# A change to a kernel

A Trainium2 kernel in raw Bass. Each change is traced through the code before it is run; then its result is given, and at the end why.

## The inputs

From the reference program:

~~~python
D_MODEL = 1024
BATCH = 1
SEQ = 1024
DEPTH = 1
DEC_BATCH = 8
DEC_SEQ = 4
PAST_LEN = 512
PAGE_SIZE = 128
MIX_WIDTH = D_MODEL
GDN_WIDTH = MIX_WIDTH // 2
GDN_HEADS = 4
GDN_DK = GDN_WIDTH // GDN_HEADS
GDN_DV = GDN_WIDTH // GDN_HEADS
GDN_CONV = 4
GDN_CHUNK = 64
DIFF_WIDTH = MIX_WIDTH - GDN_WIDTH
DIFF_HEADS = 4
DIFF_DV = DIFF_WIDTH // DIFF_HEADS
DIFF_DQK = DIFF_DV // 2
Q_BLOCK = 128
D_FF = 2816
FFN_CONV = 3
EPS = 1e-6
COL_GDN_Z = 3 * GDN_WIDTH
COL_GDN_B = 4 * GDN_WIDTH
COL_GDN_A = COL_GDN_B + GDN_HEADS
COL_DIFF = COL_GDN_A + GDN_HEADS
IN_COLS = COL_DIFF + 3 * DIFF_WIDTH
kernel_name = 'hybrid_gdn_diffattn_step'
~~~

The reference program's inputs, by name, type and shape:

~~~text
x_prompt: float32 [1, 1024, 1024]
x_sample: float32 [8, 4, 1024]
state_gdn_conv: float32 [1, 8, 3, 1536]
state_gdn_S: float32 [1, 8, 4, 128, 128]
cache_k: float32 [1, 40, 128, 4, 128]
cache_v: float32 [1, 40, 128, 4, 128]
page_table: int32 [8, 4]
state_ffn_conv: float32 [1, 8, 2, 5632]
attn_norm_g: float32 [1, 1024]
w_in: float32 [1, 1024, 3592]
gdn_conv_w: float32 [1, 4, 1536]
gdn_A_log: float32 [1, 4]
gdn_dt_bias: float32 [1, 4]
gdn_out_norm_g: float32 [1, 128]
diff_q_norm_g: float32 [1, 64]
diff_k_norm_g: float32 [1, 64]
diff_lambda_q1: float32 [1, 64]
diff_lambda_k1: float32 [1, 64]
diff_lambda_q2: float32 [1, 64]
diff_lambda_k2: float32 [1, 64]
diff_subln_g: float32 [1, 128]
w_out: float32 [1, 1024, 1024]
ffn_norm_g: float32 [1, 1024]
w_up: float32 [1, 1024, 5632]
ffn_conv_w: float32 [1, 3, 5632]
ffn_conv_b: float32 [1, 5632]
w_down: float32 [1, 2816, 1024]
~~~

## The kernel

This version passes the check below. Parts that the changes do not touch are left out, as marked.

~~~python
import math
from contextlib import ExitStack
import concourse.bass as bass
from concourse import mybir
F32 = mybir.dt.float32
F32R = mybir.dt.float32r
BF16 = mybir.dt.bfloat16
I32 = mybir.dt.int32
ALU = mybir.AluOpType
ACT = mybir.ActivationFunctionType
AX = mybir.AxisListType
P = 128
D = 1024
KT = D // P
SEQ = 1024
NB = 8
NL = 4
NS = NB * NL
T = SEQ + NS
NG = 3
TG = T // NG
H = 4
DH = 128
HALF = 64
# ... lines 25 to 31 left out
PAGE = 128
NPG = 4
PAST = NPG * PAGE
# ... lines 35 to 38 left out
NT = SEQ // P
CREDIT = 2
# ... lines 41 to 51 left out
def r32(ap):
    return ap.bitcast(F32)
# ... lines 54 to 57 left out
class Memory:
    def __init__(self, nc, base=16512, limit=229344):
        self.nc, self.top, self.limit, self.held = nc, base, limit, ExitStack()
    def take(self, size):
        at = (self.top + 31) // 32 * 32
        self.top = at + size
        assert self.top <= self.limit, (self.top, self.limit)
        return at
    def at(self, name, shape, dt, offset):
        return self.nc.alloc_sbuf_tensor_at(name, shape, dt, offset=offset)
    def sb(self, name, shape, dt=F32):
        return self.at(name, shape, dt, self.take(math.prod(shape[1:]) * (2 if dt == BF16 else 4)))
    def ps(self, name, shape, dt=F32):
        return self.held.enter_context(self.nc.psum_tensor(name, shape, dt))
    def free(self):
        self.held.close()
def hybrid_step(nc, i, o):
    held = []
    def sem(name):
        held.append(nc.alloc_semaphore(name=name))
        return held[-1]
# ... lines 79 to 83 left out
    x_scratch = nc.dram_tensor("x_scratch", (P, KT, T), F32, kind="Internal").ap()
# ... lines 85 to 87 left out
    keep = Memory(nc)
    c = {
        "ident": keep.sb("ident", [P, P]),
# ... lines 91 to 100 left out
    feat = keep.at("feat", [P, 5 * H, T], F32, feat_at)
    ba = keep.sb("ba", [P, NT + 1, 2 * H])
    x_split = Memory(nc, keep.top)
    x_hi = x_split.sb("x_hi", [P, KT, T], F32R)
    x_lo = x_split.sb("x_lo", [P, KT, T], F32R)
    c["free"] = x_split.top
    c["buf_at"] = (keep.limit - 4 * 4 * G_BUF) // 32 * 32
# ... lines 108 to 113 stand in the diff
    assert c["limit"] <= c["buf_at"]
    held.extend(z_out)
    phase(delta_and_attention, i, o, c, feat, ba, key_in, at_scratch, dd_scratch, z_out)
    phase(sample_stage, i, o, c, feat, ba, key_in, z_scratch)
    o_split = Memory(nc, keep.top)
# ... lines 119 to 125 stand in the diff
def project_group(nc, out, g, w_hi, w_lo, x_hi, x_lo):
    for k in range(KT):
        for i, (w, x) in enumerate(((w_hi, x_hi), (w_hi, x_lo), (w_lo, x_hi))):
# ... lines 129 to 131 left out
def norm_and_projection(nc, i, o, c, feat, ba, x_hi, x_lo, x_scratch, z_scratch, z_out, sem):
    m = Memory(nc, c["free"], c["buf_at"])
    raw = [m.sb(f"win_raw{s}", [P, KT, P]) for s in range(2)]
    w_hi = [m.sb(f"win_hi{s}", [P, KT, P], F32R) for s in range(2)]
    w_lo = [m.sb(f"win_lo{s}", [P, KT, P], F32R) for s in range(2)]
# ... lines 137 to 149 left out
    sq = [m.at(f"head_sq{s}", [P, TG], F32, scale_at + 4 * TG * s) for s in range(2)]
# ... lines 151 to 161 left out
    x_in = [flat[:, t * D:(t + 1) * D] for t in range(NT + 1)]
# ... lines 163 to 183 left out
    loaded = [sem(f"win_loaded{s}") for s in range(2)]
    split_hi, split_lo = sem("win_split_hi"), sem("win_split_lo")
    projected, evacuated = sem("win_projected"), sem("win_evacuated")
    state_put, tail_kept = sem("g_state_put"), sem("g_tail_kept")
    tap0, taps, tap_step = sem("g_tap0"), sem("g_taps"), sem("g_tap_step")
    pads = sem("g_pads")
    ba_loaded, ba_split, ba_projected, ba_kept, ba_turned, ba_put = (
        sem(f"ba_{x}") for x in ("loaded", "split", "projected", "kept", "turned", "put"))
# ... lines 192 to 237 left out
    def bank(kind, x):
# ... lines 239 to 260 left out
    with nc.Block() as block:
        @block.sync
        def _(sp):
# ... lines 264 to 273 left out
            def load(n, s, col):
                sp.wait_ge(split_lo, done(n - 2))
                sp.dma_start(raw[s][:, :, :], w[:, :, bass.ds(col, P)]).then_inc(loaded[s], 16)
# ... lines 277 to 305 left out
        def _(pool):
# ... lines 307 to 336 left out
            def square(j):
# ... lines 338 to 356 left out
                hi, lo = hi_lo(j)
# ... lines 358 to 363 left out
        def _(act):
# ... lines 365 to 399 left out
            def high(n, s):
                act.wait_ge(loaded[s], high_loaded(n, s))
                act.wait_ge(projected, done(n - 2))
                nc.scalar.activation(w_hi[s][:, :, :], raw[s][:, :, :], ACT.Copy).then_inc(split_hi, 1)
# ... lines 404 to 508 left out
        def _(dve):
# ... lines 510 to 512 left out
            def low(n, s):
                dve.wait_ge(split_hi, done(n))
                nc.vector.tensor_tensor(w_lo[s][:, :, :], raw[s][:, :, :], r32(w_hi[s][:, :, :]),
                                        ALU.subtract).then_inc(split_lo, 1)
# ... lines 517 to 523 left out
                nc.vector.tensor_scalar(diag[t % 2][0:n, 0:n], c["ident"][0:n, 0:n], rstd[0:n, t:t + 1], None, ALU.mult
                                        ).then_inc(diag_made, 1)
# ... lines 526 to 663 left out
        def _(pe):
# ... lines 665 to 692 left out
            nc.tensor.transpose(psum[0][:, 0, 0:20], rows[:, :], c["ident"][0:20, 0:20]).then_inc(rows_turned, 1)
# ... lines 694 to 757 left out
            def sum_squares(j):
# ... lines 759 to 763 left out
                summed = halves_r if e else ones_r
                hi, lo = hi_lo(j)
# ... lines 766 to 798 left out
def chunk_masks(nc, m, sem, n, name):
    up = m.sb(f"{name}_up", [n, n])
# ... lines 801 to 844 left out
def delta_and_attention(nc, i, o, c, feat, ba, key_in, at_scratch, dd_scratch, z_out, sem):
# ... lines 846 to 854 left out
    AT, PT, kbg, kdec, vb, qg = (pair_of(n, W4) for n in ("c_AT", "c_PT", "c_kbg", "c_kdec", "c_vb", "c_qg"))
    e_row = [m.sb(f"c_e_row{s}", W4) for s in range(3)]
    AT_off = m.sb("c_AT_off", W4)
    ET, u, wT, vn, S_dec = (m.sb(f"c_{n}", W4) for n in ("ET", "u", "wT", "vn", "S_dec"))
# ... lines 859 to 865 left out
    up, far, ranks_made, emit_ranks = chunk_masks(nc, m, sem, P, "c")
# ... lines 867 to 880 left out
    scored, maxed, expd, inverted, weighted, scaled, mapped = (
        sem(f"a_{n}") for n in ("scored", "maxed", "expd", "inverted", "weighted", "scaled", "mapped"))
# ... lines 883 to 893 left out
    D_kept, DT_kept, decayed, vn_ready, S_done = (sem(f"c_{n}") for n in ("D_kept", "DT_kept", "decayed", "vn_ready", "S_done"))
# ... lines 895 to 897 left out
    NC = NT
# ... lines 899 to 936 left out
    def cols(h, b, at=0):
# ... lines 938 to 956 left out
    with nc.Block() as block:
# ... lines 958 to 1083 left out
                    mm = nc.tensor.matmul(chain[0][:, h * P:(h + 1) * P], beta(n)[:, h:h + 1].to_broadcast([P, P]), c["ident"][:, :],
                                          start=True, stop=True)
# ... lines 1086 to 1103 left out
                    mm = nc.tensor.transpose(side[:, h * P:(h + 1) * P], feat[:, H + h, toks(n)], c["ident"][:, :])
# ... lines 1105 to 1112 left out
                    mm = nc.tensor.transpose(side[:, h * P:(h + 1) * P], feat[:, 2 * H + h, toks(n)], c["ident"][:, :])
# ... lines 1114 to 1225 left out
                    mm = nc.tensor.transpose(turned_ps[:, j, :], e[a % NE][0][:, b * P:(b + 1) * P], c["ident"][:, :])
# ... lines 1227 to 1290 left out
        def _(act):
# ... lines 1292 to 1335 left out
            def keep_o(n):
                act.wait_ge(o_done, n + 1)
                bank = side if n < NC - 1 else chain[0]
# ... lines 1339 to 1369 left out
        def _(dve):
# ... lines 1371 to 1432 left out
            def next_state(n):
                dve.wait_ge(S_product, n + 1)
                dve.wait_ge(decayed, n + 1)
                nc.vector.tensor_tensor(S[(n + 1) % 2][:, :, :], heads(side[:, :]), S_dec[:, :, :], ALU.add).then_inc(S_done, 1)
            def maxima(a):
                n = (units[a][1] + 1) * P
                dve.wait_ge(scored, 2 * a + 2)
# ... lines 1440 to 1488 left out
            new_values(NC - 1)
# ... lines 1490 to 1505 stand in the diff
    gb = m.sb("s_gb", [P, 2])
    eg, nbeg, dec, o_sq, o_root = (m.sb(f"s_{n}", [P, 1]) for n in ("eg", "nbeg", "dec", "o_sq", "o_root"))
# ... lines 1508 to 1514 stand in the diff
    NR = H * RW
    NK = 3
# ... lines 1517 to 1523 stand in the diff
    zero16 = m.sb("p_zero16", [P, P], BF16)
    e = [m.sb(f"p_e{t}", [P, PAST + NS]) for t in range(NBT)]
# ... lines 1526 to 1533 left out
    sign_row = m.sb("p_sign_row", [1, P])
# ... lines 1535 to 1551 stand in the diff
    bank_a, bank_b = m.ps("s_bank_a", [P, 512]), m.ps("s_bank_b", [P, 512])
    key_ps = [m.ps(f"p_key_ps{x}", [P, 512]) for x in range(2)]
# ... lines 1554 to 1556 left out
    masks_ready, rows_ready, zero_made, pe_done = (sem(f"s_{n}") for n in ("masks_ready", "rows_ready", "zero_made", "pe_done"))
    act_done, dve_done, q_rows_put, decayed = (sem(f"s_{n}") for n in ("act_done", "dve_done", "q_rows_put", "decayed"))
    PE = {n: k + 1 for k, n in enumerate("first kv_turned A AA DT w vn qS o S0 S1 S2 S3 S4 S5 S6 S7 o_turned".split())}
    SC = {n: k + 1 for k, n in enumerate("gb e_row eg ET w o_sq o o_root".split())}
    DV = {n: k + 1 for k, n in enumerate(
        "fold w_zero q_zero far own arg dec KE AT PT nbeg kbg kdec vb I_AT A I_AA DT vn spread0 spread1 "
# ... lines 1563 to 1565 left out
    made, setup_ps, setup_sb, q_put = sem("p_made"), sem("p_setup_ps"), sem("p_setup_sb"), sem("p_q_put")
    key_turned, key_kept = ([sem(f"p_{n}{x}") for x in range(2)] for n in ("key_turned", "key_kept"))
# ... lines 1568 to 1573 stand in the diff
        sem(f"o_{x}") for x in ("squared", "sq_summed", "totalled", "rooted", "inverted", "hi_done", "lo_done", "spread", "normed", "gated"))
    few_squared, few_summed, few_rooted, few_inverted, few_normed = (
        sem(f"o_few_{x}") for x in ("squared", "summed", "rooted", "inverted", "normed"))
    def mine(h):
        return slice(h * NS, (h + 1) * NS)
    AT_EROW, AT_GB, AT_ROW, AT_LATER, AT_KK, AT_KQ = 0, P, P + NS, P + 2 * NS, P + 3 * NS, P + 4 * NS
    def first_cols(at, n=NS):
# ... lines 1581 to 1600 left out
        h, half = head_and_half(x)
# ... lines 1602 to 1607 left out
    with nc.Block() as block:
        @block.sync
        def _(sp):
            sp.dma_start(state[:, :, :], i["state_gdn_S"][0].rearrange("b h k v -> k (b h) v")).then_inc(state_in, 16)
            for b in range(NK, NB):
# ... lines 1613 to 1615 left out
                if b == NK:
                    sp.dma_start(v_new[:, :], o["v_sample"].rearrange("a b l h d -> (a b l) (h d)")).then_inc(vn_in, 16)
                    sp.dma_start(z_few[:, :, :], z_scratch[:, :, SEQ:T]).then_inc(z_few_in, 16)
                    sp.dma_start(zT, z_scratch[:, :, 0:SEQ]).then_inc(z_in, 16)
            for b in range(NV, NB):
                for x in range(2):
                    sp.wait_ge(key_turned[x], 2 * b)
# ... lines 1623 to 1630 stand in the diff
                pool.memset(t[:, :], fill).then_inc(masks_ready, 1)
            pool.wait_ge(masks_ready, 3)
            for t, n, fill in ((up, NS, 0.0), (far_wide, P, NEG)):
# ... lines 1634 to 1648 left out
            nc.gpsimd.tensor_tensor(row_g[:, :, :], over(up[:, :], 1, R), over(g_gate, 2, R), ALU.mult).then_inc(rows_ready, 1)
            nc.gpsimd.tensor_tensor(row_b[:, :, :], over(c["ident"][0:NS, 0:NS], 1, R), over(b_gate, 2, R), ALU.mult
                                    ).then_inc(rows_ready, 1)
            pool.memset(zero16[:, :], 0.0).then_inc(zero_made, 1)
            pool.memset(strip[:, :], 0.0).then_inc(strip_zero, 1)
            pool.memset(o_eps[:, :], DH * EPS).then_inc(strip_zero, 1)
            pool.wait_ge(strip_zero, 2)
            pool.memset(strip[:, 1:2], 1.0).then_inc(strip_made, 1)
# ... lines 1657 to 1659 left out
            for t in range(NBT):
                for x in range(2):
                    lo = x * HALF
# ... lines 1663 to 1683 left out
            pool.wait_ge(act_done, SC["e_row"])
            pool.wait_ge(dve_done, DV["q_zero"])
            nc.gpsimd.tensor_tensor(own_tokens(q_rows[:, :, :]), q.rearrange("p h (b l) -> p h b l", b=NB),
                                    e_row[:, :, :].rearrange("p h (b l) -> p h b l", b=NB), ALU.mult).then_inc(q_rows_put, 1)
# ... lines 1688 to 1719 left out
                    nc.tensor.matmul(first_cols(AT_GB + 1, 1)[mine(h), :], c["ident"][0:NS, 0:NS], b_gate[:, h:h + 1], start=True, stop=True)
# ... lines 1721 to 1732 left out
                        mm = nc.tensor.matmul(bank_b[mine(h), x * DH:(x + 1) * DH], rows[:, h, :], c["ident"][:, :], start=True, stop=True)
# ... lines 1734 to 1737 left out
                    mm = nc.tensor.matmul(bank_a[mine(h), 0:NS], AT[mine(h), :], c["ident"][mine(h), mine(h)], start=True, stop=True)
# ... lines 1739 to 1786 left out
                nc.tensor.transpose(bank_b[:, 0:P], o_rows[:, :], c["ident"][:, :]).then_inc(pe_done, 1)
# ... lines 1788 to 1793 left out
                    nc.tensor.transpose(fresh_ps[1][:, t * NS:(t + 1) * NS], maskT[:, t, :], c["ident"][0:NS, 0:NS])
# ... lines 1795 to 1834 left out
                    nc.tensor.transpose(score[t][:, j * P:(j + 1) * P], e[t][:, j * PAGE:(j + 1) * PAGE], c["ident"][:, :])
                nc.tensor.transpose(fresh_ps[t][0:NS, 0:P], e[t][:, PAST:PAST + NS], c["ident"][:, :]).then_inc(map_turned, 1)
# ... lines 1837 to 1850 left out
                    mm = nc.tensor.transpose(fresh_ps[t][:, h * P:(h + 1) * P], out_rows[t][:, h * DH:(h + 1) * DH], c["ident"][:, :])
# ... lines 1852 to 1922 left out
        def _(act):
            nc.scalar.preload_act_table(ACT.Exp)
            def square(g, t):
# ... lines 1926 to 1928 left out
                nc.scalar.activation(sq[t % SET][:, 0:width(g)], head_out[t][:, GROUPS[g]], ACT.Square).then_inc(squared, 1)
            def keep_keys(b, first=False):
                for h in (0, 2):
                    act.wait_ge(key_turned[0], 2 * b + h // 2 + 1)
                    if b >= 2 and h == 0:
                        act.wait_ge(scored, b - 1)
                    nc.scalar.copy(keyT[b % 2][:, h, :], key_ps[0][:, :]).then_inc(key_kept[0], 1)
# ... lines 1936 to 1944 left out
            def keep_out(t):
                act.wait_ge(multiplied, t + 1)
                nc.scalar.copy(out_rows[t], score[t][:, :]).then_inc(out_kept, 1)
            def root(g):
                act.wait_ge(sq_summed, NH * (g + 1))
# ... lines 1950 to 1953 left out
            def high(g):
                act.wait_ge(inverted, g + 1)
                if g >= 2:
                    act.wait_ge(spread_done, NH * (g - 1))
                nc.scalar.copy(roots_hi[g % 2][:, 0:width(g)], roots[:, 0:width(g)]).then_inc(hi_done, 1)
            keep_keys(0, first=True)
            act.wait_ge(pe_done, PE["first"])
            nc.scalar.copy(gb[:, :], first_cols(AT_GB, 2)).then_inc(act_done, 1)
            nc.scalar.activation(e_row[:, :, :], first_cols(AT_EROW, P).rearrange("p (h t) -> p h t", h=H), ACT.Exp).then_inc(act_done, 1)
# ... lines 1963 to 1970 left out
            for b in range(NB):
# ... lines 1972 to 1976 left out
                if b == SB:
                    nc.scalar.preload_act_table(ACT.Exp)
                if b + 1 < NB:
                    keep_keys(b + 1)
                if b < 2:
                    for t in range(SET):
                        square(b + 1, t)
                    high(b)
# ... lines 1985 to 2002 stand in the diff
            keep_out(0)
            nc.scalar.preload_act_table(ACT.Sqrt)
            act.wait_ge(act_done, SC["o"])
            nc.scalar.activation(o_root[:, :], o_sq[:, :], ACT.Sqrt, bias=o_eps[:, :], scale=1.0).then_inc(act_done, 1)
# ... lines 2007 to 2009 left out
            def root_few(t):
                act.wait_ge(few_summed, t + 1)
# ... lines 2012 to 2017 stand in the diff
            root_few(1)
        @block.vector
        def _(dve):
            def keep_keys(b, spreads=None):
                for h in range(H):
                    if h % 2:
                        dve.wait_ge(key_turned[1], 2 * b + h // 2 + 1)
                        if b >= 2 and h == 1:
                            dve.wait_ge(scored, b - 1)
                        nc.vector.tensor_copy(keyT[b % 2][:, h, :], key_ps[1][:, :]).then_inc(key_kept[1], 1)
# ... lines 2028 to 2030 left out
                nc.vector.tensor_reduce(out=fold[:, :], in_=c["ident"][:, :].rearrange("p (h t) -> p t h", h=H), axis=AX.X, op=ALU.add
                                        ).then_inc(dve_done, 1)
# ... lines 2033 to 2040 left out
            def delta_first():
                dve.wait_ge(act_done, SC["e_row"])
                dve.wait_ge(dve_done, DV["far"])
                nc.vector.scalar_tensor_tensor(out=ET[:, :], in0=first_cols(AT_ROW), scalar=gb[:, 0:1], in1=far[:, :],
                                               op0=ALU.subtract, op1=ALU.add).then_inc(dve_done, 1)
# ... lines 2046 to 2054 left out
            def delta_by_token():
                dve.wait_ge(pe_done, PE["kv_turned"])
                dve.wait_ge(dve_done, DV["nbeg"])
                for out, x, scale in ((kbg, 0, nbeg[:, :]), (kdec, 0, dec[:, :]), (vb, 1, gb[:, 1:2])):
                    nc.vector.tensor_scalar(out[:, :], bank_b[:, x * DH:(x + 1) * DH], scale, None, ALU.mult).then_inc(dve_done, 1)
                nc.vector.tensor_tensor(I_AT[:, :], fold[:, :], AT[:, :], ALU.subtract).then_inc(dve_done, 1)
# ... lines 2061 to 2069 left out
            def delta_new():
                dve.wait_ge(pe_done, PE["vn"])
                nc.vector.tensor_copy(vn[:, :], bank_b[:, 0:DH]).then_inc(dve_done, 1)
# ... lines 2073 to 2134 left out
            def low(g):
                n = width(g)
                dve.wait_ge(hi_done, g + 1)
                nc.vector.tensor_tensor(roots_lo[g % 2][:, 0:n], roots[:, 0:n], r32(roots_hi[g % 2][:, 0:n]), ALU.subtract
                                        ).then_inc(lo_done, 1)
# ... lines 2140 to 2151 left out
                nc.vector.tensor_copy(spread_r[:, x * SET:(x + 1) * SET, :], over(c["ident"][:, x:P:NS], 2, [P, SET, P])
                                      ).then_inc(spread_made, 1)
# ... lines 2154 to 2195 left out
            keep_map(1)
            add_rows(0)
# ... lines 2198 to 2203 stand in the diff
def output_and_mlp(nc, i, o, c, feat, o_hi, o_lo, o_at, feat_at, x_scratch, sem):
# ... lines 2205 to 2213 stand in the diff
    rstd = m.sb("h_rstd", [P, T])
    rows = m.sb("f_rows", [NRW, Q * P])
    x_hi = m.at("h_hi", [P, KT, T], F32R, feat_at + 4 * 3 * H * T)
    low_at = [feat_at + 4 * k * T for k in range(4)] + [m.take(4 * T) for k in range(4)]
    x_lo = [m.at(f"h_lo{k}", [P, T], F32R, low_at[k]) for k in range(KT)]
    square = [m.at(f"h_square{k}", [P, T], F32, low_at[k]) for k in range(KT)]
# ... lines 2220 to 2230 left out
    y_few = m.at("y_few", [NS, D], F32, feat_at)
    up = [m.ps(f"f_up{b}", [P, 512]) for b in range(4)]
    down = [m.ps(f"f_down{b}", [P, 512]) for b in range(4)]
    w_o = i["w_out"][0].rearrange("(k p) n -> p k n", p=P)
    w_u = i["w_up"][0].rearrange("(k p) n -> p k n", p=P)
    w_d = i["w_down"][0]
# ... lines 2237 to 2243 stand in the diff
    pads, state_put, tail_kept = sem("f_pads"), sem("f_state_put"), sem("f_tail_kept")
    tap0, tap1, taps, activated = (sem(f"f_{x}") for x in ("tap0", "tap1", "taps", "activated"))
# ... lines 2246 to 2251 stand in the diff
    FIRST = NO * NG
    ND = KT * NG
    TURNS = FT // 2
# ... lines 2255 to 2264 stand in the diff
            def load(n, s, src):
                if not isinstance(n, int) or n >= 2:
                    sp.wait_ge(split_lo, done(n - 2))
                sp.dma_start(raw[s][:, :, :], src).then_inc(loaded[s], 16)
            def load_up(m_, s, p):
                load(NO + m_, s, w_u[:, :, bass.ds(p * P + s * FF, P)])
# ... lines 2271 to 2276 left out
                sp.dma_start(rows[NB * F_PAD + CF:NRW, :], i["ffn_conv_b"][:, a:b]).then_inc(rows_in, 16)
            def load_down(it):
# ... lines 2279 to 2288 stand in the diff
                load_up(k, k, 0)
# ... lines 2290 to 2299 left out
                    load_up(4 * it + k, k % 2, 2 * it + 1)
# ... lines 2301 to 2315 stand in the diff
            pool.sem_inc(tail_kept, CREDIT)
# ... lines 2317 to 2320 left out
            with pool.Fori(0, FT) as it:
                for s in range(2):
                    n, j = 2 * it + s, it + s * FT
                    pool.wait_ge(taps, done(n - 2))
# ... lines 2325 to 2327 left out
                for s in range(2):
                    n, j = 2 * it + s, it + s * FT
                    pool.wait_ge(unit_kept, RING + 1 + unit_of(n, 2))
                    nc.gpsimd.tensor_copy(tail[:, bass.ds(j, 1), 0:F_PAD], pre[s][:, SEQ:SEQ + F_PAD].unsqueeze(1))
                    nc.gpsimd.tensor_copy(tail[:, bass.ds(j, 1), F_PAD:F_TAIL].rearrange("p o (b r) -> p (o b) r", r=F_PAD),
# ... lines 2333 to 2353 stand in the diff
                nc.scalar.activation(x_hi[:, n, :], hT[:, n, :], ACT.Copy, scale=c["cols"][:, KT + n:KT + n + 1]).then_inc(h_hi_done, 1)
                if n < NO - 1:
                    high(n + 2, n % 2)
            act.wait_ge(totalled, 1)
            for g in range(NG):
                nc.scalar.activation(rstd[:, g * TG:(g + 1) * TG], down[g][:, 0:TG], ACT.Sqrt, bias=c["eps"][:, :], scale=1.0
# ... lines 2360 to 2363 left out
            def first_tap(it, k):
                m_, s, p = 4 * it + k, k % 2, 2 * it + k // 2
                j = p + s * FT
                act.wait_ge(unit_kept, RING + 1 + unit_of(m_, 2))
# ... lines 2368 to 2374 left out
            def activate(it, k):
                act.wait_ge(taps, done(4 * it + k))
                nc.scalar.activation(acc[0][:, 0:F_OUT], acc[0][:, 0:F_OUT], ACT.Silu).then_inc(activated, 1)
            def gate_high(p, x):
                act.wait_ge(gated, p + 1)
                nc.scalar.copy(g_hi[:, x, :], prod[:, :]).then_inc(gate_hi, 1)
            def turn(it, first=False, last=False):
# ... lines 2382 to 2394 left out
                if not first:
                    act.wait_ge(partial, ND * it)
                nc.scalar.copy(d_hi[:, :, :], raw_d[:, :, :]).then_inc(d_split_hi, 1)
# ... lines 2398 to 2403 left out
            first_tap(LAST, 3)
            for q in range(NTG):
                if q == 5:
                    gate_high(2 * LAST + 1, 1)
                act.wait_ge(tail_turned, q + 1)
                nc.scalar.copy(tail_tok[:, q * 4 * P:(q + 1) * 4 * P], up[2 + q % 2][0:F_TAIL, :]).then_inc(tail_rows, 1)
# ... lines 2410 to 2426 stand in the diff
                dve.wait_ge(split_hi, done(n))
                nc.vector.tensor_tensor(w_lo[s][:, :, :], raw[s][:, :, :], r32(w_hi[s][:, :, :]), ALU.subtract).then_inc(split_lo, 1)
            def residual(n, g):
# ... lines 2430 to 2436 stand in the diff
                dve.wait_ge(squared, n + 1)
# ... lines 2438 to 2442 left out
            def h_low(n):
                dve.wait_ge(h_hi_done, n + 1)
                dve.wait_ge(gathered, n + 1)
                nc.vector.scalar_tensor_tensor(out=x_lo[n][:, :], in0=hT[:, n, :], scalar=c["cols"][:, KT + n:KT + n + 1],
                                               in1=r32(x_hi[:, n, :]), op0=ALU.mult, op1=ALU.subtract).then_inc(h_lo_done, 1)
            def keep_rows(q):
# ... lines 2449 to 2461 stand in the diff
                for g in range(NG):
# ... lines 2463 to 2465 left out
                if n < NO - 1:
                    low(n + 2, n % 2)
# ... lines 2468 to 2476 left out
            def evacuate(it, u):
# ... lines 2478 to 2480 left out
                if g == 0:
                    dve.wait_ge(taps, done(m_ - 2))
# ... lines 2483 to 2489 left out
                else:
                    nc.vector.tensor_tensor(pre[s][:, F_PAD + g * TG:F_SAMPLE], ps[:, 0:TG - NS], rstd[:, g * TG:SEQ], ALU.mult)
                    nc.vector.tensor_tensor(samples(pre[s], F_SAMPLE, F_PAD, F_PAD, NL),
                                            ps[:, TG - NS:TG].rearrange("p (b l) -> p b l", b=NB),
                                            rstd[:, SEQ:T].rearrange("p (b l) -> p b l", b=NB), ALU.mult).then_inc(unit_kept, 1)
            def later_taps(it, k):
                m_, s, p = 4 * it + k, k % 2, 2 * it + k // 2
                j = p + s * FT
                for t in (1, 2):
                    dve.wait_ge(tap0 if t == 1 else tap1, (m_ + 1) if t == 1 else done(m_))
                    nc.vector.scalar_tensor_tensor(
                        out=acc[s][:, 0:F_OUT], in0=pre[s][:, t:t + F_OUT],
                        scalar=col[:, bass.ds(j, 1), NB * F_PAD + t:NB * F_PAD + t + 1].rearrange("p o r -> p (o r)"),
                        in1=acc[s][:, 0:F_OUT], op0=ALU.mult, op1=ALU.add).then_inc(tap1 if t == 1 else taps, 1)
            def gate(p):
                dve.wait_ge(activated, p + 1)
                dve.wait_ge(taps, done(2 * p + 1))
# ... lines 2507 to 2511 left out
            def gate_low(p, x):
                dve.wait_ge(gate_hi, p + 1)
                nc.vector.tensor_tensor(g_lo[:, x, :], prod[:, :], r32(g_hi[:, x, :]), ALU.subtract).then_inc(gate_lo, 1)
            def add(it, d, bank):
                dve.wait_ge(partial, ND * it + (d + 1))
                h = hT[:, d // NG, (d % NG) * TG:(d % NG + 1) * TG]
                nc.vector.tensor_tensor(h, bank[:, 0:TG], h, ALU.add).then_inc(summed, 1)
            def turn(it, first=False, last=False):
# ... lines 2520 to 2556 left out
                nc.vector.tensor_tensor(d_lo[:, :, :], raw_d[:, :, :], r32(d_hi[:, :, :]), ALU.subtract).then_inc(d_split_lo, 1)
# ... lines 2558 to 2560 left out
            with dve.Fori(1, LAST) as it:
                turn(it)
            turn(LAST, last=True)
            later_taps(LAST, 3)
            gate(2 * LAST + 1)
# ... lines 2566 to 2571 stand in the diff
                pe.wait_ge(rows_in, 48 * (q + 1))
                for j in range(Q):
                    mm = nc.tensor.transpose(down[q][:, j * NRW:(j + 1) * NRW], rows[:, j * P:(j + 1) * P], c["ident"][0:NRW, 0:NRW])
                mm.then_inc(rows_turned, 1)
# ... lines 2576 to 2583 stand in the diff
                    if k == KT - 1:
                        mm.then_inc(unit_done, 1)
            for n in range(1, NO):
                s = n % 2
                pe.wait_ge(split_lo, done(n))
                for g in range(NG):
                    u = NG * n + g
                    pe.wait_ge(unit_kept, u + 1)
                    project_group(nc, up[u % RING][:, 0:TG], g, w_hi[s], w_lo[s], o_hi, o_lo).then_inc(unit_done, 1)
                if 1 <= n < 5:
                    turn_rows(n - 1)
            pe.wait_ge(split_lo, done(NO))
# ... lines 2596 to 2602 stand in the diff
                    mm.then_inc(totalled, 1)
                pe.wait_ge(h_lo_done, k + 1)
                for g in range(NG):
                    at = slice(g * TG, (g + 1) * TG)
                    for x, (a, b) in enumerate(((w_hi, x_hi[:, k, at]), (w_hi, x_lo[k][:, at]), (w_lo, x_hi[:, k, at]))):
                        mm = nc.tensor.matmul(up[g][:, 0:TG], a[0][:, k, :], b, start=(k + x == 0), stop=(k == KT - 1 and x == 2))
                    if k == KT - 1:
                        mm.then_inc(unit_done, 1)
            def up_unit(it, u):
                k, g = u // NG, u % NG
                m_, s = 4 * it + k, k % 2
                if g == 0:
                    pe.wait_ge(split_lo, done(NO + m_))
# ... lines 2616 to 2628 left out
            def down_unit(it, d):
                pe.wait_ge(summed, ND * it + (d + 1))
                down_part(down[d % RING], d, (0, 1), True, True).then_inc(partial, 1)
# ... lines 2632 to 2648 left out
                    mm = nc.tensor.transpose(up[2 + q % 2][0:F_TAIL, j * P:(j + 1) * P], tail[:, 4 * q + j, :], c["ident"][:, :])
                mm.then_inc(tail_turned, 1)
            def turn_y(t):
                pe.wait_ge(summed, RING + ND * LAST + NG * t + NG)
                for half in range(2):
                    if t >= 1:
                        pe.wait_ge(y_kept, 2 * t + half - 1)
# ... lines 2656 to 2658 left out
                        mm = nc.tensor.transpose(up[2 + half][:, (n % 4) * P:(n % 4 + 1) * P], hT[:, t, n * P:(n + 1) * P], c["ident"][:, :])
                    mm.then_inc(y_turned, 1)
            pe.wait_ge(unit_kept, RING + FIRST + 12 * TURNS - 1)
            pe.wait_ge(summed, RING + ND * LAST)
# ... lines 2663 to 2667 left out
            pe.wait_ge(unit_kept, RING + FIRST + 12 * TURNS)
# ... lines 2669 to 2671 left out
            for d in range(ND):
                if d < 6:
                    down_part(FINAL[d], d, (1,), False, True).then_inc(partial, 1)
                else:
                    pe.wait_ge(summed, RING + ND * LAST + d - 5)
# ... lines 2677 to 2688 stand in the diff
        'w_up', 'ffn_conv_w', 'ffn_conv_b', 'w_down']
_OUTS = [('y_prompt', (1, SEQ, D)), ('y_sample', (NB, NL, D)), ('gdn_conv_prompt', (1, 1, G_PAD, 3 * GW)),
         ('gdn_S_prompt', (1, 1, H, DH, DH)), ('k_prompt', (1, 1, SEQ, H, DH)), ('v_prompt', (1, 1, SEQ, H, DH)),
         ('ffn_conv_prompt', (1, 1, F_PAD, 2 * FF)), ('gdn_conv_sample', (1, NB, G_PAD, 3 * GW)),
         ('gdn_S_sample', (1, NB, H, DH, DH)), ('k_sample', (1, NB, NL, H, DH)), ('v_sample', (1, NB, NL, H, DH)),
# ... lines 2694 to 2710 left out
~~~

## The check

Each version is built for the chip and then run in the instruction-level simulator with its race detector on. The run must end, and the outputs must be finite and agree with the reference within bounds. A version can fail by a data race, a semaphore race, a deadlock, NaN or inf, wrong values, a read of memory that it has not written, or a refusal by the build. The simulator fills memory that was never written with NaN and refuses most reads of bytes that still belong to an earlier tile. The race detector takes semaphore waits and drains, with what follows from them, as order. Queue order serves between TensorE's matmuls and transposes, except in the row-tile case below; on another engine it does not order a compute instruction's write after an earlier compute instruction's read, whatever the distance. It also counts as data races, when nothing orders them, two engines on one PSUM bank and 32-partition quadrant, reads included; two matmuls from different row tiles of one tiling mode into one bank and quadrant; and two Pool instructions in which different Q7 cores both read or both write the same 16 partitions, the cores being counted from each operand's start partition. A wait on an engine's compute instruction covers its earlier compute instructions. Most reads of SBUF or PSUM bytes last written under another tensor's name are refused, padding included.

## Change 1, to the kernel above

~~~diff
--- before.py
+++ after.py
@@ -108,6 +108,12 @@
     z_out = [nc.alloc_semaphore(name=f"z_out{s}") for s in range(2)]
     phase(norm_and_projection, i, o, c, feat, ba, x_hi, x_lo, x_scratch, z_scratch, z_out)
     c["free"] = keep.top
+    w_out = Memory(nc, keep.top + 4 * 2 * KT * T)
+    w_out_at = w_out.take(6 * 4 * KT * P)
+    c["w_raw"] = [keep.at(f"w_raw{s}", [P, KT, P], F32, w_out_at + 4 * KT * P * s) for s in range(2)]
+    c["w_hi"], c["w_lo"] = ([keep.at(f"w_{x}{s}", [P, KT, P], F32R, w_out_at + 4 * KT * P * (2 + 2 * s + (x == "lo"))) for s in range(2)]
+                            for x in ("hi", "lo"))
+    c["w_out_at"], c["w_out_end"] = w_out_at, w_out.top
     NK = 3
     c["limit"] = keep.limit - NK * 4 * NPG * GW
     key_in = [keep.at(f"p_key{s}", [P, NPG, GW], F32, c["limit"] + s * 4 * NPG * GW) for s in range(NK)]
@@ -119,7 +125,7 @@
     o_at = o_split.take(4 * 2 * KT * T)
     o_hi = o_split.at("o_hi", [P, KT, T], F32R, o_at)
     o_lo = o_split.at("o_lo", [P, KT, T], F32R, o_at + 4 * KT * T)
-    c["free"] = o_split.top
+    c["free"] = c["w_out_end"]
     phase(output_and_mlp, i, o, c, feat, o_hi, o_lo, o_at, feat_at, x_scratch)
 def ln_rows(ap):
     return ap.rearrange("a (k p) -> (a k) p", p=P)
@@ -1490,16 +1496,20 @@
             next_state(NC - 1)
     m.free()
 def sample_stage(nc, i, o, c, feat, ba, key_in, z_scratch, sem):
-    m = Memory(nc, c["free"], c["limit"])
+    m = Memory(nc, c["free"], c["w_out_at"])
+    late = Memory(nc, c["w_out_at"] + 4 * 4 * KT * P, c["limit"])
+    over_raw = Memory(nc, c["w_out_at"], c["w_out_at"] + 2 * 4 * KT * P)
+    over_split = Memory(nc, over_raw.limit, late.top)
     R = [NS, H, NS]
     WP = NS + NL
     row_g, row_b = (m.sb(f"s_{n}", R) for n in ("row_g", "row_b"))
     ET, A, AT, PT, I_AT, I_AA, fold, far = (
         m.sb(f"s_{n}", [P, NS]) for n in ("ET", "A", "AT", "PT", "I_AT", "I_AA", "fold", "far"))
     DT = m.sb("s_DT", [P, P])
-    kbg, kdec, vb, vn, o_rows = (m.sb(f"s_{n}", [P, DH]) for n in ("kbg", "kdec", "vb", "vn", "o_rows"))
-    e_row = m.sb("s_e_row", [P, H, NS])
-    w_at = m.take(4 * H * NB * WP)
+    kbg, kdec, vb, vn = (over_raw.sb(f"s_{n}", [P, DH]) for n in ("kbg", "kdec", "vb", "vn"))
+    o_rows = m.sb("s_o_rows", [P, DH])
+    e_row = over_raw.sb("s_e_row", [P, H, NS])
+    w_at = over_raw.take(4 * H * NB * WP)
     w_pad = m.at("s_w_pad", [P, H, NB * WP], F32, w_at)
     q_rows = m.sb("s_q_rows", [P, H, NB * WP])
     spread = m.at("s_spread", [P, 2, NB // 2, DH], F32, w_at)
@@ -1508,7 +1518,7 @@
     state = m.sb("s_state", [P, NB * H, DH])
     own = m.sb("s_own", [P, NB])
     up, later = (m.sb(f"s_{n}", [NS, NS]) for n in ("up", "later"))
-    far_wide = m.sb("s_far_wide", [P, P])
+    far_wide = over_raw.sb("s_far_wide", [P, P])
     NBT = 2
     SB = NB // NBT
     RW = 2 * NL
@@ -1517,7 +1527,7 @@
     NV = NB - 2
     val_wide = [m.sb(f"p_val{b}", [P, NPG, GW]) for b in range(4, NV)]
     v_new = m.sb("p_v_new", [NS, GW])
-    keyT = [m.sb(f"p_keyT{s}", [P, H, PAST]) for s in range(2)]
+    keyT = [over_split.sb("p_keyT0", [P, H, PAST]), m.sb("p_keyT1", [P, H, PAST])]
     QS = NR + RW
     q_pad = [m.sb(f"p_q{t}", [P, H * SB * QS]) for t in range(NBT)]
     q_few = [m.sb(f"p_q_few{t}", [P, H * SB * RW]) for t in range(NBT)]
@@ -1535,17 +1545,17 @@
     sign = m.sb("p_sign", [P, 1])
     NH = 2 * H
     SET = 4
-    sq = [m.sb(f"o_sq{x}", [P, TG]) for x in range(2)] + [e[x][:, 0:TG] for x in range(2)]
+    sq = [late.sb(f"o_sq{x}", [P, TG]) for x in range(2)] + [e[x][:, 0:TG] for x in range(2)]
     sq_few = [sq[t][:, 0:H * SB * NL].rearrange("p (h n) -> p h n", h=H) for t in range(NBT)]
     o_junk = sq[0][:, 0:DH]
     roots_few = [m.sb(f"o_roots_few{t}", [P, H, SB * NL]) for t in range(NBT)]
-    strip = m.sb("o_strip", [P, NS + 1])
-    spread_r = m.sb("o_spread_r", [P, NH, P], F32R)
+    strip = late.sb("o_strip", [P, NS + 1])
+    spread_r = late.sb("o_spread_r", [P, NH, P], F32R)
     o_eps = m.sb("o_eps", [P, 1])
-    z_few = m.sb("o_z_few", [P, H, NS])
-    roots = m.sb("o_roots", [P, TG])
-    roots_hi = [m.sb(f"o_roots_hi{x}", [P, TG], F32R) for x in range(2)]
-    roots_lo = [m.sb(f"o_roots_lo{x}", [P, TG], F32R) for x in range(2)]
+    z_few = late.sb("o_z_few", [P, H, NS])
+    roots = late.sb("o_roots", [P, TG])
+    roots_hi = [late.sb(f"o_roots_hi{x}", [P, TG], F32R) for x in range(2)]
+    roots_lo = [late.sb(f"o_roots_lo{x}", [P, TG], F32R) for x in range(2)]
     head_out = [feat[:, t if t < H else 2 * H + t, :] for t in range(NH)]
     zT = feat[:, 4 * H:5 * H, 0:SEQ]
     GROUPS = [slice(0, TG), slice(TG, 2 * TG), slice(2 * TG, SEQ), slice(SEQ, T)]
@@ -1568,6 +1578,7 @@
     scored, fresh_scored, masked, max_parts, maxed, expd, summed, inverse, weight, weighted, map_turned, map_kept, multiplied, out_kept, out_turned, out_added = (
         sem("p_" + n) for n in ("scored fresh_scored masked max_parts maxed expd summed inverse weight weighted map_turned "
                                 "map_kept multiplied out_kept out_turned out_added").split())
+    w_in, w_high = [sem(f"o_w_in{n}") for n in range(2)], sem("o_w_high")
     z_in, z_few_in, z_made, strip_zero, strip_made, spread_made = (
         sem(f"o_{x}") for x in ("z_in", "z_few_in", "z_made", "strip_zero", "strip_made", "spread_made"))
     squared, sq_summed, totalled, rooted, inverted, hi_done, lo_done, spread_done, normed, gated = (
@@ -1623,8 +1634,12 @@
                 for j in range(NPG):
                     sp.dma_start(key_in[(b - 1) % NK][j:PAGE:NPG, :, :], load_page(sp, i, c, "cache_v", b, j)).then_inc(v_in[b], 16)
             sp.wait_ge(dve_done, DV["S7"])
+            sp.wait_ge(decayed, H)
+            for n in range(2):
+                sp.dma_start(c["w_raw"][n][:, :, :], i["w_out"][0].rearrange("(k p) n -> p k n", p=P)[:, :, n * P:(n + 1) * P]).then_inc(w_in[n], 16)
             sp.dma_start(o["gdn_S_sample"][0].rearrange("b h k v -> k (b h) v"), state[:, :, :]).then_inc(state_out, 16)
             sp.wait_ge(state_out, 16)
+            sp.wait_ge(w_in[1], 16)
         @block.gpsimd
         def _(pool):
             for t, fill in ((up, 1.0), (far_wide, 0.0), (later, 1.0)):
@@ -1985,18 +2000,17 @@
                     for t in range(SET, NH):
                         square(b + 1, t)
                     root(b + 1)
-                if b == 2:
-                    act.wait_ge(z_in, 16)
-                    for t in range(H):
-                        nc.scalar.activation(zT[:, t, :], zT[:, t, :], ACT.Silu).then_inc(z_made, 1)
-                    act.wait_ge(z_few_in, 16)
-                    nc.scalar.activation(z_few[:, :, :], z_few[:, :, :], ACT.Silu).then_inc(z_made, 1)
                 if b == 3:
                     high(2)
                     act.wait_ge(pe_done, PE["o"])
                     act.wait_ge(sq_summed, NH * NG)
                     nc.scalar.activation(o_junk, bank_a[:, 0:DH], ACT.Square, accum_out=o_sq[:, :]).then_inc(act_done, 1)
                     nc.scalar.copy(o_rows[:, :], bank_a[:, 0:DH]).then_inc(act_done, 1)
+                    act.wait_ge(z_in, 16)
+                    for t in range(H):
+                        nc.scalar.activation(zT[:, t, :], zT[:, t, :], ACT.Silu).then_inc(z_made, 1)
+                    act.wait_ge(z_few_in, 16)
+                    nc.scalar.activation(z_few[:, :, :], z_few[:, :, :], ACT.Silu).then_inc(z_made, 1)
                 if b == SB:
                     exps(0)
             exps(1)
@@ -2012,6 +2026,9 @@
                 nc.scalar.activation(roots_few[t][:, :, :], key_ps[t][:, 0:H * SB * NL].rearrange("p (h n) -> p h n", h=H), ACT.Sqrt,
                                      bias=o_eps[:, :], scale=1.0).then_inc(few_rooted, 1)
             square_few(0)
+            act.wait_ge(w_in[0], 16)
+            act.wait_ge(scored, NB)
+            nc.scalar.copy(c["w_hi"][0][:, :, :], c["w_raw"][0][:, :, :]).then_inc(w_high, 1)
             keep_out(1)
             root_few(0)
             square_few(1)
@@ -2198,6 +2215,8 @@
             delta_norm()
             delta_gate()
             norm_few(0)
+            dve.wait_ge(w_high, 1)
+            nc.vector.tensor_tensor(c["w_lo"][0][:, :, :], c["w_raw"][0][:, :, :], r32(c["w_hi"][0][:, :, :]), ALU.subtract)
             add_rows(1)
             norm_few(1)
     m.free()
@@ -2205,9 +2224,7 @@
     m = Memory(nc, c["free"])
     hT = feat[:, H:3 * H, :]
     head_out = [feat[:, t if t < H else 2 * H + t, :] for t in range(2 * H)]
-    raw = [m.sb(f"w_raw{s}", [P, KT, P]) for s in range(2)]
-    w_hi = [m.sb(f"w_hi{s}", [P, KT, P], F32R) for s in range(2)]
-    w_lo = [m.sb(f"w_lo{s}", [P, KT, P], F32R) for s in range(2)]
+    raw, w_hi, w_lo = c["w_raw"], c["w_hi"], c["w_lo"]
     NRW = NB * F_PAD + CF + 1
     Q = 11
     col = m.sb("f_col", [P, 2 * FT, NRW])
@@ -2237,7 +2254,8 @@
     loaded = [sem(f"w_loaded{s}") for s in range(2)]
     split_hi, split_lo = sem("w_split_hi"), sem("w_split_lo")
     unit_done, unit_kept = sem("unit_done"), sem("unit_kept")
-    x_in, o_hi_done, o_lo_done = sem("x_in"), sem("w_o_hi_done"), sem("w_o_lo_done")
+    x_in = [sem("x_in_first"), sem("x_in_rest")]
+    o_hi_done, o_lo_done = sem("w_o_hi_done"), sem("w_o_lo_done")
     squared, gathered, h_hi_done, h_lo_done = (sem(f"hn_{x}") for x in ("squared", "gathered", "hi_done", "lo_done"))
     totalled, rooted, inverted = (sem(f"hn_{x}") for x in ("totalled", "rooted", "inverted"))
     rows_in, rows_turned, rows_kept = sem("f_rows_in"), sem("f_rows_turned"), sem("f_rows_kept")
@@ -2246,6 +2264,7 @@
     gated, gate_hi, gate_lo = (sem(f"f_{x}") for x in ("gated", "gate_hi", "gate_lo"))
     d_loaded, d_split_hi, d_split_lo, partial, summed = (sem(f"dn_{x}") for x in ("loaded", "split_hi", "split_lo", "partial", "summed"))
     tail_turned, tail_rows, tail_out = sem("f_tail_turned"), sem("f_tail_rows"), sem("f_tail_out")
+    few_turned, few_kept, last_kept = sem("y_few_turned"), sem("y_few_kept"), sem("y_last_kept")
     y_turned, y_kept, y_out = sem("y_turned"), sem("y_kept"), [sem(f"y_out{s}") for s in range(2)]
     RING = 4
     NO = KT
@@ -2255,10 +2274,11 @@
     LAST = TURNS - 1
     NTG = 2 * FT // 4
     FINAL = up[0:2] + down
+    FEW = FINAL[0:3]
     def unit_of(m_, g):
         return FIRST + 3 * m_ + g
     def w_loads(n):
-        return 8 * n + 16
+        return 8 * n
     with nc.Block() as block:
         @block.sync
         def _(sp):
@@ -2279,10 +2299,11 @@
                 sp.dma_start(raw_d[:, :, :], w_d[bass.ds(it * (2 * P), 2 * P), :].rearrange("(x p) d -> p x d", x=2)
                              ).then_inc(d_loaded, 16)
             for n in range(NO):
-                load(n, n % 2, w_o[:, :, n * P:(n + 1) * P])
+                if n >= 2:
+                    load(n, n % 2, w_o[:, :, n * P:(n + 1) * P])
                 if n < 2:
                     for t in ((0,), range(1, KT))[n]:
-                        sp.dma_start(hT[:, t, :], x_scratch[:, t, :]).then_inc(x_in, 16)
+                        sp.dma_start(hT[:, t, :], x_scratch[:, t, :]).then_inc(x_in[n], 16)
                 if n % 2:
                     load_rows(n // 2)
             for k in range(2):
@@ -2301,15 +2322,20 @@
             sp.wait_ge(tail_rows, NTG)
             sp.dma_start(o["ffn_conv_prompt"].rearrange("a b r w -> (a b r) w"), tail_tok[0:F_PAD, :]).then_inc(tail_out, 16)
             sp.dma_start(o["ffn_conv_sample"].rearrange("a b r w -> (a b r) w"), tail_tok[F_PAD:F_TAIL, :]).then_inc(tail_out, 16)
-            for t in range(KT):
+            y_rows = o["y_prompt"].rearrange("a (n p) d -> p (a n) d", p=P)
+            for t in range(KT - 1):
                 sp.wait_ge(y_kept, 2 * t + 2)
-                sp.dma_start(o["y_prompt"].rearrange("a (n p) d -> p (a n) d", p=P)[:, :, t * P:(t + 1) * P], y[t % 2][:, :, :]
-                             ).then_inc(y_out[t % 2], 16)
-            sp.wait_ge(y_kept, 2 * KT + 2)
+                sp.dma_start(y_rows[:, :, t * P:(t + 1) * P], y[t % 2][:, :, :]).then_inc(y_out[t % 2], 16)
+            t = KT - 1
+            sp.wait_ge(y_kept, 2 * t + 1)
+            sp.dma_start(y_rows[:, 0:NT // 2, t * P:(t + 1) * P], y[t % 2][:, 0:NT // 2, :]).then_inc(y_out[t % 2], 16)
+            sp.wait_ge(last_kept, 1)
+            sp.dma_start(y_rows[:, NT // 2:NT, t * P:(t + 1) * P], y[t % 2][:, NT // 2:NT, :]).then_inc(y_out[t % 2], 16)
+            sp.wait_ge(few_kept, 3)
             sp.dma_start(o["y_sample"].rearrange("b l d -> (b l) d"), y_few[:, :]).then_inc(tail_out, 16)
             sp.wait_ge(tail_out, 48)
-            for s in range(2):
-                sp.wait_ge(y_out[s], 16 * KT // 2)
+            sp.wait_ge(y_out[0], 16 * KT // 2)
+            sp.wait_ge(y_out[1], 16 * KT // 2 + 16)
         @block.gpsimd
         def _(pool):
             pool.sem_inc(state_put, CREDIT)
@@ -2333,21 +2359,21 @@
                                           samples(pre[s], F_SAMPLE, F_PAD, NL, F_PAD)).then_inc(tail_kept, 1)
         @block.scalar
         def _(act):
-            act.sem_inc(split_hi, CREDIT)
-            nc.scalar.preload_act_table(ACT.Sqrt)
+            act.sem_inc(split_hi, CREDIT + 1)
             def high(n, s):
-                act.wait_ge(loaded[s], w_loads(n - s))
+                if not isinstance(n, int) or n >= 2:
+                    act.wait_ge(loaded[s], w_loads(n - s))
                 if not isinstance(n, int) or n >= 2:
                     act.wait_ge(unit_done, 3 * n - 3)
                 nc.scalar.copy(w_hi[s][:, :, :], raw[s][:, :, :]).then_inc(split_hi, 1)
-            def o_high(t):
-                nc.scalar.copy(o_hi[:, t, :], head_out[t]).then_inc(o_hi_done, 1)
-            for t in range(3):
-                o_high(t)
-            high(0, 0)
-            for t in range(3, KT):
+            def o_high(t, at=slice(0, T)):
+                nc.scalar.copy(o_hi[:, t, at], head_out[t][:, at]).then_inc(o_hi_done, 1)
+            for g in range(NG):
+                o_high(0, slice(g * TG, (g + 1) * TG))
+            for t in range(1, KT):
                 o_high(t)
             high(1, 1)
+            nc.scalar.preload_act_table(ACT.Sqrt)
             for n in range(NO):
                 act.wait_ge(unit_kept, RING + 3 * n + 3)
                 nc.scalar.activation(square[n][:, :], hT[:, n, :], ACT.Square).then_inc(squared, 1)
@@ -2410,17 +2436,20 @@
             for t in range(KT):
                 if t >= 2:
                     act.wait_ge(y_out[t % 2], 16 * (t // 2))
-                for half in range(2):
+                if t == KT - 1:
+                    act.wait_ge(few_turned, 1)
+                    nc.scalar.copy(y_few[:, 0:512], FEW[0][0:NS, :]).then_inc(few_kept, 1)
+                for half in range(2 if t < KT - 1 else 1):
                     act.wait_ge(y_turned, 2 * t + half + 1)
                     nc.scalar.copy(y[t % 2][:, 4 * half:4 * half + 4, :], up[2 + half][:, :].rearrange("p (n d) -> p n d", d=P)
                                    ).then_inc(y_kept, 1)
-            for half in range(2):
-                act.wait_ge(y_turned, 2 * KT + half + 1)
-                nc.scalar.copy(y_few[:, half * 512:(half + 1) * 512], up[2 + half][0:NS, :]).then_inc(y_kept, 1)
+            act.wait_ge(few_turned, 3)
+            nc.scalar.copy(y_few[:, 512 + 3 * P:512 + 4 * P], FEW[2][0:NS, 0:P]).then_inc(few_kept, 1)
         @block.vector
         def _(dve):
-            for x in (split_lo, taps, tap1):
+            for x in (taps, tap1):
                 dve.sem_inc(x, CREDIT)
+            dve.sem_inc(split_lo, CREDIT + 1)
             dve.sem_inc(unit_kept, RING)
             dve.sem_inc(summed, RING)
             def low(n, s):
@@ -2430,7 +2459,7 @@
                 u = NG * n + g
                 dve.wait_ge(unit_done, u + 1)
                 if g == 0:
-                    dve.wait_ge(x_in, 16 * (n + 1))
+                    dve.wait_ge(x_in[min(n, 1)], 16 * (KT - 1) if n else 16)
                 h = hT[:, n, g * TG:(g + 1) * TG]
                 nc.vector.tensor_tensor(h, up[u % RING][:, 0:TG], h, ALU.add).then_inc(unit_kept, 1)
             def gather(n):
@@ -2449,13 +2478,12 @@
                 dve.wait_ge(rows_turned, q + 1)
                 nc.vector.tensor_copy(col[:, q * Q:(q + 1) * Q, :].rearrange("p j r -> p (j r)"),
                                       down[q][:, 0:Q * NRW]).then_inc(rows_kept, 1)
-            def o_low(t):
-                dve.wait_ge(o_hi_done, t + 1)
-                nc.vector.tensor_tensor(o_lo[:, t, :], head_out[t], r32(o_hi[:, t, :]), ALU.subtract).then_inc(o_lo_done, 1)
-            for t in range(3):
-                o_low(t)
-            low(0, 0)
-            for t in range(3, KT):
+            def o_low(t, g=NG - 1, at=slice(0, T)):
+                dve.wait_ge(o_hi_done, t + g + 1)
+                nc.vector.tensor_tensor(o_lo[:, t, at], head_out[t][:, at], r32(o_hi[:, t, at]), ALU.subtract).then_inc(o_lo_done, 1)
+            for g in range(NG):
+                o_low(0, g, slice(g * TG, (g + 1) * TG))
+            for t in range(1, KT):
                 o_low(t)
             low(1, 1)
             for n in range(NO):
@@ -2566,6 +2594,11 @@
             gate_low(2 * LAST + 1, 1)
             for d in range(ND):
                 add(LAST, d, FINAL[d % 6])
+            dve.wait_ge(few_turned, 2)
+            nc.vector.tensor_copy(y_few[:, 512:512 + 3 * P], FEW[1][0:NS, 0:3 * P]).then_inc(few_kept, 1)
+            dve.wait_ge(y_out[1], 16 * ((KT - 1) // 2))
+            dve.wait_ge(y_turned, 2 * KT)
+            nc.vector.tensor_copy(y[1][:, NT // 2:NT, :], up[3][:, :].rearrange("p (n d) -> p n d", d=P)).then_inc(last_kept, 1)
         @block.tensor
         def _(pe):
             def turn_rows(q):
@@ -2576,8 +2609,9 @@
             pe.wait_ge(split_lo, done(0))
             pe.wait_ge(unit_kept, NG)
             for k in range(KT):
-                pe.wait_ge(o_lo_done, k + 1)
                 for g in range(NG):
+                    if k == 0 or g == 0:
+                        pe.wait_ge(o_lo_done, g + 1 if k == 0 else NG + k)
                     at = slice(g * TG, (g + 1) * TG)
                     for x, (a, b) in enumerate(((w_hi, o_hi), (w_hi, o_lo), (w_lo, o_hi))):
                         mm = nc.tensor.matmul(up[g][:, 0:TG], a[0][:, k, :], b[:, k, at], start=(k + x == 0), stop=(k == KT - 1 and x == 2))
@@ -2596,7 +2630,7 @@
             pe.wait_ge(unit_kept, FIRST + NG)
             pe.wait_ge(rows_kept, 4)
             for k in range(KT):
-                if k == KT - 2:
+                if k == KT // 2:
                     pe.wait_ge(gathered, KT)
                     for g in range(NG):
                         mm = nc.tensor.matmul(down[g][:, 0:TG], c["ones"][:, :], rstd[:, g * TG:(g + 1) * TG], start=True, stop=True)
@@ -2677,12 +2711,15 @@
                     down_part(FINAL[d % 6], d, (0, 1), True, True).then_inc(partial, 1)
                 if d % NG == NG - 1 and d >= 2 * NG - 1:
                     turn_y(d // NG - 1)
+            def turn_few(bank, tiles):
+                for x, t in enumerate(tiles):
+                    mm = nc.tensor.transpose(bank[0:NS, x * P:(x + 1) * P], hT[:, t, SEQ:T], c["ident"][:, :])
+                mm.then_inc(few_turned, 1)
+            pe.wait_ge(summed, RING + ND * LAST + ND - 3)
+            turn_few(FEW[0], range(0, 4))
+            turn_few(FEW[1], range(4, KT - 1))
             turn_y(KT - 1)
-            for half in range(2):
-                pe.wait_ge(y_kept, 2 * KT + half - 1)
-                for t in range(4 * half, 4 * half + 4):
-                    mm = nc.tensor.transpose(up[2 + half][0:NS, (t % 4) * P:(t % 4 + 1) * P], hT[:, t, SEQ:T], c["ident"][:, :])
-                mm.then_inc(y_turned, 1)
+            turn_few(FEW[2], (KT - 1,))
 _INS = ['x_prompt', 'x_sample', 'state_gdn_conv', 'state_gdn_S', 'cache_k', 'cache_v', 'page_table', 'state_ffn_conv',
         'attn_norm_g', 'w_in', 'gdn_conv_w', 'gdn_A_log', 'gdn_dt_bias', 'gdn_out_norm_g', 'diff_q_norm_g', 'diff_k_norm_g',
         'diff_lambda_q1', 'diff_lambda_k1', 'diff_lambda_q2', 'diff_lambda_k2', 'diff_subln_g', 'w_out', 'ffn_norm_g',
~~~

### Trace

1. Hunks in order.
- hybrid_step: allocates `w_raw`, `w_hi`, `w_lo` above the o_hi/o_lo span. The last phase starts at `w_out_end`.
- sample_stage allocation: split into `m`, `late`, `over_raw`, `over_split`.
- Semaphores `w_in[0..1]` and `w_high` are added.
- SP: loads `w_raw` after S7 and `decayed`. It waits `w_in[1]` at the end.
- ACT: the Silu block moves from b==2 to b==3. It also makes `w_hi[0]`.
- DVE: makes `w_lo[0]`.
- output_and_mlp: no loads 0 and 1, `CREDIT + 1`, `w_loads` = 8n, `x_in` split in two, head 0 split in thirds, totals at k==4.
- Tail: `few_turned`, `few_kept`, `last_kept`, `FEW` banks, last y tile halved.

2. Layout. KT*T*8 = 67584 bytes, a multiple of 32, so `w_out_at` equals the end of o_hi/o_lo. Offsets: raw 0 and 4096, hi0 8192, lo0 12288, hi1 16384, lo1 20480, end 24576. `late` begins at +16384. `over_raw` has 8192 bytes: kbg, kdec, vb, vn 2048; e_row 512; w_at 4*4*8*36 = 4608; far_wide 512. The sum is 7680, which fits. `over_split` has 8192 bytes and keyT0 takes 4*4*512 = 8192, an exact fit.

3. Does `m` fit in 67584? Printed takes: row_g/b 1024, eight small 1024, DT 512, o_rows 512, q_rows 4608, gb and five columns 192, state 16384, own 32, up/later 256, val 16384, v_new 2048, keyT1 8192, q_pad 5120, q_few 1024, zero16 256, e 4352, sign_row 512, sign 32, roots_few 512, o_eps 32. That is 63008, leaving 4576 for lines left out. `late` needs 2816+160+4096+512+1408+2816+2816 = 14624. Its limit is 229344-24576 = 204768, so keep.top may be at most 106176. Printed keep items give 16512+84480+512+288 = 101792, again with left-out rest. Neither total can be closed; no overflow is shown.

4. Are over_raw bytes dead when SP writes `w_raw`? The DMA waits `dve_done, DV["S7"]` and `decayed, H`. DVE S7 comes after PE S7, and the PE list puts w, vn, qS and o before S0; these and S0 to S7 read kbg, kdec, vb, vn, w_pad and spread. The remaining likely e_row reader is the decay step, and `decayed` is waited too. far_wide is read for the early masks. The lines making `decayed` are left out, so the count H is taken from the wait. No printed line contradicts it.

5. Are w_hi[0]/w_lo[0] over keyT0 safe? keyT0 serves b = 0, 2, 4, 6. Its readers are the score matmuls. The gate `scored, b - 1` for reuse shows one increment per b, so `scored, NB` covers b=6. DVE's pieces of keyT0 precede `scored` through `key_kept`. ACT also waits `w_in[0], 16`, a full DMA count. DVE waits `w_high, 1`, which carries the ACT write, the DMA and `scored`. `w_lo` reads only bytes written under its operands' own names.

6. Could the new ACT wait on `w_in[0]` hang? It needs S7 on DVE and SP past its key_turned waits, before `keep_out(1)`. DVE's own wait on `w_high` comes after norm_few(0) and before add_rows(1). ACT reaches `w_high` before keep_out(1) and root_few(0), so DVE's norm_few(0) cannot block it. SP's remaining loads wait `key_turned`, met by the time `scored` reaches NB. S7's exact place is left out, but the S names belong to the delta chain, whose result ACT takes at b==3.

7. Silu moved. Within ACT's b==3 it now follows waits for PE "o" and `sq_summed` 24. A cycle would need o, the sums or another wait that ACT now passes before the block, such as those of `high(2)`, to depend on a z consumer. The sums need ACT squares, issued at b=0 and b=1 for groups 1 and 2. Consumers of `z_made` in DVE/Pool are left out, so this stays a modest risk. `z_in` is issued by SP at its own b==3 iteration, which fits a later wait.

8. Last phase counts. The pattern of `done` is CREDIT+n+1. split_hi and split_lo start at 3 = done(0); high(1,1) and low(1,1) make 4 = done(1). n=2: load waits done(0), loaded[0] becomes 16, and w_loads(2)=16. n=3: loaded[1] 16, w_loads(2)=16. n=8: fourth load on slot 0, 64 = 8*8. `raw[1]` is read without a DMA wait, but SP closed the earlier phase with `sp.wait_ge(w_in[1], 16)`. x_in[0] reaches 16 and x_in[1] reaches 7*16 = 112, the value waited.

9. Head 0 thirds. o_hi_done is 1, 2, 3, then 4 for t=1. o_low waits t+g+1: 1, 2, 3, then 1+2+1 = 4, and for t=7 it is 10. PE waits 1, 2, 3, then NG+k: 4 up to 10, the total. Correct.

10. Totals at k==4. `gathered, KT` depends on squares after the residuals. PE already waited `unit_kept, FIRST + NG`, which stands in its program order after all its projection matmuls. Nothing in gather needs up matmuls k≥4. The down banks were released by `rows_kept, 4` and differ from up[g], whose accumulations remain open. No bank interference.

11. Tail banks. FEW = up0, up1, down0. `summed` at RING+ND*LAST+21 means adds d=0..20 are over; d=18, 19, 20 used exactly FINAL 0, 1, 2. Adds 21..23 use down1..3. Tiles 0..6 are complete, as turn_few(0..6) needs. Tile 7 is transposed after turn_y(7), which waits the whole sum. ACT reads up0, up2, then down0; DVE reads up1, then up3. PE writes up3 only after y_kept 14, so ACT's tile 6 read is over.

12. Tail waits. y_kept runs 14 after t=6, then 15; SP waits 15. turn_y(7) needs 13 and 14. DVE waits y_out[1] 48, loads of t=1, 3, 5. Could the 7a DMA's increments confuse this? 7a starts only after y_kept 15, which ACT issues after itself waiting 48, so the first 48 all landed. Final y_out[1] is 3*16+32 = 80 = 64+16; y_out[0] is 64. few_kept is 3, with cols 0:512, 512:896 and 896:1024 all covered. PE order few1, few2, y15, y16, few3 matches ACT and DVE orders, so no cycle. y_few overlays x_lo[0], read by PE long before few_turned.

13. Weighing. No printed line fails. The riskiest new access is the DMA into `w_raw` over kbg/e_row/spread, closed by `sp.wait_ge(dve_done, DV["S7"])` with `sp.wait_ge(decayed, H)`. Residual risks are unprinted space and the Silu order. The forecast is a pass.

Verdict before the run: it passes the check (chance of passing: 82 in 100).

### Result

The version passed the check. It also gave the right result on a Trainium2 chip.

## Why change 1 passed

A near version failed with a semaphore race:

~~~text
SemaphoreRace: DVE (I-10461) waits for semaphore $106 x_in >= 16, which can be met by SP (I-9841) (incremented it to 16) and also by SP (I-9848) (incremented it to 128): on hardware the wait may pass after either.
~~~

From that version to this one:

~~~diff
--- before.py
+++ after.py
@@ -2255,5 +2255,6 @@
     split_hi, split_lo = sem("w_split_hi"), sem("w_split_lo")
     unit_done, unit_kept = sem("unit_done"), sem("unit_kept")
-    x_in, o_hi_done, o_lo_done = sem("x_in"), sem("w_o_hi_done"), sem("w_o_lo_done")
+    x_in = [sem("x_in_first"), sem("x_in_rest")]
+    o_hi_done, o_lo_done = sem("w_o_hi_done"), sem("w_o_lo_done")
     squared, gathered, h_hi_done, h_lo_done = (sem(f"hn_{x}") for x in ("squared", "gathered", "hi_done", "lo_done"))
     totalled, rooted, inverted = (sem(f"hn_{x}") for x in ("totalled", "rooted", "inverted"))
@@ -2303,5 +2304,5 @@
                 if n < 2:
                     for t in ((0,), range(1, KT))[n]:
-                        sp.dma_start(hT[:, t, :], x_scratch[:, t, :]).then_inc(x_in, 16)
+                        sp.dma_start(hT[:, t, :], x_scratch[:, t, :]).then_inc(x_in[n], 16)
                 if n % 2:
                     load_rows(n // 2)
@@ -2459,5 +2460,5 @@
                 dve.wait_ge(unit_done, u + 1)
                 if g == 0:
-                    dve.wait_ge(x_in, 16 * (n + 1))
+                    dve.wait_ge(x_in[min(n, 1)], 16 * (KT - 1) if n else 16)
                 h = hT[:, n, g * TG:(g + 1) * TG]
                 nc.vector.tensor_tensor(h, up[u % RING][:, 0:TG], h, ALU.add).then_inc(unit_kept, 1)
~~~

The closest known danger is `x_in`. SP issues the load of `hT[:, 0, :]` and seven more with no wait between them. In the near version all eight raised one semaphore, and DVE's first residual waited for 16. The message names that wait and two increments, to 16 and to 128. The Trainium skill's DMA page gives the rule: DMAs in flight on one semaphore can fill its count together, because each engine posts its own +1. Sixteen could thus arrive before tile 0 has landed, and the add would use stale bytes. That outcome on a chip is not run.

Here `then_inc(x_in[n], 16)` gives tile 0 its own semaphore, whose only total is 16. The other seven share `x_in[1]`, and `dve.wait_ge(x_in[min(n, 1)], 16 * (KT - 1) if n else 16)` asks for 112, all they can give. Neither wait can be met by a part of the loads.

The kernel before the change also had one `x_in` and `16 * (n + 1)`. It had a weight load between the first and the other seven, but no wait there. DVE's first wait on `x_in` there followed `low(1, 1)`, which hung through `high(1, 1)` on the full count of that weight load. That load was issued after tile 0's, and this change takes it out of the phase. Whether this is why the checker accepted the old wait is not shown.

The trace in hindsight. Step 8 decided the nearest risk: 16 and 7*16 = 112 are full totals. It checked only that the counts are reached, and did not say why the split is needed, namely that a shared count can be filled by other DMAs in flight. Step 12 misnames the `y_out[1]` DMAs of t = 1, 3 and 5, which are stores to `y_prompt`, not loads. Steps 3, 4, 6 and 7 rested on left-out lines: the space totals, the makers of `decayed`, the place of S7 and the consumers of `z_made`. Step 5 inferred one `scored` increment per b from the gate `scored, b - 1`. The pass settles that the space fits and that this Silu order does not hang; for reuse of the old bytes it shows no race on the checked run.

To carry over. When loads share a semaphore and no wait separates them, check that each wait asks for the full total of all loads in flight on it, that the load needed early has its own semaphore, or that another wait already shows the counted loads landed.
